# A change to a kernel

A Trainium2 kernel in Tile for eight cores. Each change is traced through the code before it is run; then its result is given, and at the end why.

## The inputs

From the reference program:

~~~python
D_MODEL = 1024
BATCH = 1
SEQ = 1024
DEPTH = 1
PLE_DIM = 256
N_DIFF_HEADS = 8
DIFF_HEAD_DIM = 64
DIFF_V_DIM = 2 * DIFF_HEAD_DIM
N_RET_HEADS = 4
RET_KEY_DIM = 128
RET_VAL_DIM = 2 * RET_KEY_DIM
D_FF = 4 * D_MODEL
Q_BLOCK = 128
RET_CHUNK = 128
EPS = 1e-6
DIFF_QK_W = N_DIFF_HEADS * 2 * DIFF_HEAD_DIM
DIFF_V_W = N_DIFF_HEADS * DIFF_V_DIM
RET_QK_W = N_RET_HEADS * RET_KEY_DIM
RET_V_W = N_RET_HEADS * RET_VAL_DIM
IN_SPLITS = (DIFF_QK_W, DIFF_QK_W, DIFF_V_W,
             RET_QK_W, RET_QK_W, RET_V_W, RET_V_W,
             D_MODEL, D_MODEL)
D_IN = sum(IN_SPLITS)
kernel_name = "hybrid_diffattn_retention_gated_block"
_drawn_inputs = setup_float32
def setup_float32(seed: int = 0) -> dict:
    key = jax.random.key(0)
    ks = jax.random.split(key, 24)
    f32 = jnp.float32
    nrm = lambda k, shape, s: (jax.random.normal(k, shape, f32) * s)
    gain = lambda k, shape: 1.0 + 0.02 * jax.random.normal(k, shape, f32)
    L = DEPTH
    return {
        "x": nrm(ks[0], (BATCH, SEQ, D_MODEL), 1.0),
        "p": nrm(ks[1], (DEPTH, BATCH, SEQ, PLE_DIM), 1.0),
        "g_mix": gain(ks[2], (L, D_MODEL)),
        "w_in": nrm(ks[3], (L, D_MODEL, D_IN), D_MODEL ** -0.5),
        "lam_q1": nrm(ks[4], (L, DIFF_HEAD_DIM), 0.1),
        "lam_k1": nrm(ks[5], (L, DIFF_HEAD_DIM), 0.1),
        "lam_q2": nrm(ks[6], (L, DIFF_HEAD_DIM), 0.1),
        "lam_k2": nrm(ks[7], (L, DIFF_HEAD_DIM), 0.1),
        "g_diff_sub": gain(ks[8], (L, DIFF_V_DIM)),
        "g_ret_sub": gain(ks[9], (L, N_RET_HEADS, RET_VAL_DIM)),
        "w_branch_diff": nrm(ks[10], (L, DIFF_V_W, D_MODEL), DIFF_V_W ** -0.5),
        "w_branch_ret": nrm(ks[11], (L, RET_V_W, D_MODEL), RET_V_W ** -0.5),
        "w_out": nrm(ks[12], (L, D_MODEL, D_MODEL), D_MODEL ** -0.5),
        "g_mlp": gain(ks[13], (L, D_MODEL)),
        "w_ff1": nrm(ks[14], (L, D_MODEL, D_FF), D_MODEL ** -0.5),
        "w_ff2": nrm(ks[15], (L, D_FF, D_MODEL), D_FF ** -0.5),
        "g_ple": gain(ks[16], (L, D_MODEL)),
        "w_ple_gate": nrm(ks[17], (L, D_MODEL, D_MODEL), D_MODEL ** -0.5),
        "w_ple": nrm(ks[18], (L, PLE_DIM, D_MODEL), PLE_DIM ** -0.5),
        "g_final": gain(ks[19], (D_MODEL,)),
    }
def setup_float32(seed=0):
    import zlib
    import numpy as np
    out = dict(_drawn_inputs(seed))
    spreads = {}
    factors = {'g_mix': 2.93,
     'lam_k1': 4.391,
     'lam_q2': 4.605,
     'g_diff_sub': 178.721,
     'g_ret_sub': 75.953,
     'g_mlp': 10.022,
     'g_ple': 200.0,
     'g_final': 22.994,
     'p': 8.0,
     'w_ple_gate': 8.0,
     'w_ple': 8.0}
    for name, (base, spread) in spreads.items():
        noise = np.random.default_rng([zlib.crc32(name.encode()), seed]).standard_normal(out[name].shape)
        drawn = base * np.exp(spread * noise) if base else spread * noise
        out[name] = __import__('jax').numpy.asarray(drawn.astype(out[name].dtype))
    for name, factor in factors.items():
        out[name] = (out[name] * factor).astype(out[name].dtype)
    return out
def setup_inputs():
    return {k: jnp.asarray(v).astype(jnp.bfloat16) for k, v in setup_float32(0).items()}
~~~

## The kernel

This version passes the check below. Lines that stand in the diff are not repeated here, as marked.

~~~python
import numpy as np
from contextlib import ExitStack
import concourse.bass as bass
import concourse.tile as tile
from concourse import mybir
F32 = mybir.dt.float32
F16 = mybir.dt.float16
BF16 = mybir.dt.bfloat16
ACT = mybir.ActivationFunctionType
ALU = mybir.AluOpType
GROUPS = [list(range(8))]
EPS = 1e-6
P = 128
NT = 8
def input_shard_spec():
    return {}
def _tables():
    f = np.float64
    ident = np.eye(P, dtype=np.float16)
    q = np.arange(P)[:, None].astype(f)
    u = np.arange(1024)[None, :].astype(f)
    bias = np.zeros((8, P, 1024), np.float16)
    for h in range(8):
        slope = 2.0 ** (-(h + 1))
        dist = q + 896 - u
# ... lines 26 to 38 stand in the diff
    out = outs[0]
    ident_np, bias_np, dm_np, cst_np = _tables()
    ident_d = nc.inline_tensor(ident_np, name="ident_tab")
    bias_d = nc.inline_tensor(bias_np, name="bias_tab")
    dm_d = nc.inline_tensor(dm_np, name="dm_tab")
    cst_d = nc.inline_tensor(cst_np, name="cst_tab")
    pid = nc.sync.partition_id()
    w_in = ins["w_in"]
# ... lines 47 to 59 stand in the diff
            r = []
            for j in range(src.shape[1] // 512):
                t = slot([P, NT, 512])
# ... lines 63 to 91 stand in the diff
        for t in range(4, 8):
            load_x(t)
        w_sec(wq[:, :, 256:384], pid * 128 + 2048)
        biasT = attn.tile([P, 1024], F16, name="biasT")
        nc.sync.dma_start(out=biasT[:], in_=bias_d[bass.ds(pid, 1), :, :].rearrange("o p f -> p (o f)"))
        lamt = const.tile([P, 4, 64], BF16, name="lamt")
        for j, n in enumerate(("lam_q1", "lam_k1", "lam_q2", "lam_k2")):
            nc.sync.dma_start(out=lamt[:, j, :], in_=ins[n][0, :].partition_broadcast(P))
# ... lines 100 to 112 stand in the diff
        nc.sync.dma_start(out=gcol[:, 0:1], in_=ins["g_diff_sub"][0, :].rearrange("(p o) -> p o", o=1))
        nc.sync.dma_start(
            out=gcol[:, 1:2],
# ... lines 116 to 158 stand in the diff
        kT = attn.tile([P, 1024], F16, name="kT")
# ... lines 160 to 184 stand in the diff
            ps = projT(wq, 1, c)
            nc.scalar.copy(kT[:, cs], ps[:])
            ps = mm.tile([P, 4, P], F32, name="ps", tag="mm")
            for t in range(4):
                for k in range(NT):
# ... lines 190 to 203 stand in the diff
            n = (i + 1) * P
            l2 = small.tile([P, 2], F32, name="l2")
            pexp = []
            for c in range(2):
                sc = big.tile([P, 1024], F32, name="sc", tag="big")
                for n0 in range(0, n, 512):
                    n1 = min(n, n0 + 512)
                    nc.tensor.matmul(sc[:, n0:n1], qz[:, c, i * P:(i + 1) * P], kT[:, n0:n1], start=True, stop=True)
                mx = small.tile([P, 1], F32, name="mx")
                nc.vector.tensor_tensor_reduce(
                    out=sc[:, :n], in0=sc[:, :n], in1=biasT[:, 1024 - n:], scale=-1.0, scalar=3.0e38,
                    op0=ALU.add, op1=ALU.min, accum_out=mx[:])
                pe = attn.tile([P, 1024], F16, name="pe", tag="pe", bufs=4)
                nc.scalar.activation(pe[:, :n], sc[:, :n], ACT.Exp, scale=-1.0, bias=mx[:], accum_out=l2[:, c:c + 1])
                pexp.append(pe)
            return pexp, l2
        def att_out(i, pexp, l2):
            n = (i + 1) * P
            rec = small.tile([P, 2], F32, name="rec")
            nc.vector.reciprocal(rec[:], l2[:])
            p0, p1 = pexp
            nc.vector.tensor_scalar(p0[:, :n], p0[:, :n], rec[:, 0:1], None, ALU.mult)
            nc.vector.tensor_scalar(p1[:, :n], p1[:, :n], rec[:, 1:2], neglam[:], ALU.mult, ALU.mult)
            nc.vector.tensor_tensor(p0[:, :n], p0[:, :n], p1[:, :n], ALU.add)
            aT = attn.tile([P, NT, P], F16, name="aT", tag="aT", bufs=2)
            pa = at.tile([P, NT, P], F16, name="pa", tag="at")
            for k in range(i + 1):
                nc.tensor.transpose(pa[:, k, :], p0[:, k * P:(k + 1) * P], ident[:])
            nc.scalar.copy(aT[:, 0:i + 1, :], pa[:, 0:i + 1, :])
# ... lines 233 to 413 stand in the diff
~~~

## The check

Each version is built for the chip and then run in the instruction-level simulator with its race detector on. The run must end, and the outputs must be finite and agree with the reference within bounds. A version can fail by a data race, a semaphore race, a deadlock, NaN or inf, wrong values, a read of memory that it has not written, or a refusal by the build. The simulator fills memory that was never written with NaN and refuses most reads of bytes that still belong to an earlier tile. Tile gives a tile its slot at its first write; tiles of one tag take their slots in the order in which the code first writes them, while other ready work may be reordered; a deadlock over slots is found when the kernel is built. The race detector takes semaphore waits and drains, with what follows from them, as order. Queue order serves between TensorE's matmuls and transposes, except in the row-tile case below; on another engine it does not order a compute instruction's write after an earlier compute instruction's read, whatever the distance. It also counts as data races, when nothing orders them, two engines on one PSUM bank and 32-partition quadrant, reads included; two matmuls from different row tiles of one tiling mode into one bank and quadrant; and two Pool instructions in which different Q7 cores both read or both write the same 16 partitions, the cores being counted from each operand's start partition. A wait on an engine's compute instruction covers its earlier compute instructions. Most reads of SBUF or PSUM bytes last written under another tensor's name are refused, padding included.

## Change 1, to the kernel above

~~~diff
--- before.py
+++ after.py
@@ -26,13 +26,14 @@
         bias[h] = np.where(dist >= 0, -slope * dist, -60000.0).astype(np.float16)
     m = np.arange(P).astype(f)
     dm = np.zeros((8, P, P), np.float16)
-    cst = np.zeros((8, P, 4), np.float32)
+    cst = np.zeros((8, P, 12), np.float32)
     for c in range(8):
         g = np.log(1.0 - 2.0 ** (-5.0 - (c // 2)))
         dm[c] = np.where(m[None, :] >= m[:, None], np.exp(-g * (m[:, None] + 1)), 0.0)
         cst[c, :, 0] = np.exp(g * (P - 1 - m))
         cst[c, :, 1] = np.exp(g * (m + 1))
         cst[c, :, 2] = np.exp(g * P)
+        cst[c, :, 4 + 2 * (c // 2):6 + 2 * (c // 2)] = 1.0
     return ident, bias, dm, cst
 def kernel(tc, ins, outs):
     nc = tc.nc
@@ -47,13 +48,13 @@
     with ExitStack() as st:
         const = st.enter_context(tc.sbuf_pool(name="const", bufs=1))
         ring = st.enter_context(tc.sbuf_pool(name="ring", bufs=13))
-        work = st.enter_context(tc.sbuf_pool(name="work", bufs=2))
         small = st.enter_context(tc.sbuf_pool(name="small", bufs=4))
         attn_stack = ExitStack()
         attn = attn_stack.enter_context(tc.sbuf_pool(name="attn", bufs=1))
-        big = st.enter_context(tc.psum_pool(name="big", bufs=2))
-        mm = st.enter_context(tc.psum_pool(name="mm", bufs=2))
-        at = st.enter_context(tc.psum_pool(name="at", bufs=2))
+        ps_stack = ExitStack()
+        big = ps_stack.enter_context(tc.psum_pool(name="big", bufs=2))
+        mm = ps_stack.enter_context(tc.psum_pool(name="mm", bufs=2))
+        at = ps_stack.enter_context(tc.psum_pool(name="at", bufs=2))
         def slot(shape, dt=BF16):
             return ring.tile(shape, dt, name="w", tag="w")
         def load_cols(src):
@@ -63,29 +64,24 @@
                 nc.sync.dma_start(out=t[:], in_=src[:, j * 512:(j + 1) * 512].rearrange("(k p) c -> p k c", p=P))
                 r.append(t)
             return r
-        def load_rows(src):
-            r = []
-            for j in range(src.shape[0] // 512):
-                t = slot([P, 4, 1024])
-                nc.sync.dma_start(out=t[:], in_=src[j * 512:(j + 1) * 512, :].rearrange("(k p) c -> p k c", p=P))
-                r.append(t)
-            return r
         def w_sec(dst, off):
             nc.sync.dma_start(
                 out=dst, in_=w_in[0, :, bass.ds(off, P)].rearrange("(k p) c -> p k c", p=P)
             )
         head = pid // 2
-        odd = pid % 2
         ident = const.tile([P, P], F16, name="ident")
-        gmix = attn.tile([P, 1024], BF16, name="gmix")
         xs = [slot([P, 4, 1024]) for _ in range(2)]
         def load_x(t):
             nc.sync.dma_start(out=xs[t // 4][:, t % 4, :], in_=ins["x"][0, t * P:(t + 1) * P, :])
         load_x(0)
+        load_x(1)
+        grow = const.tile([32, P], BF16, name="grow")
         nc.sync.dma_start(out=ident[:], in_=ident_d[:, :])
-        nc.sync.dma_start(out=gmix[:], in_=ins["g_mix"][0, :].partition_broadcast(P))
-        for t in range(1, 4):
-            load_x(t)
+        for j, n in enumerate(("g_mix", "g_mlp", "g_ple", "g_final")):
+            src = ins[n][:] if n == "g_final" else ins[n][0, :]
+            nc.sync.dma_start(out=grow[j * 8:(j + 1) * 8, :], in_=src.rearrange("(k p) -> k p", p=P))
+        load_x(2)
+        load_x(3)
         wq = slot([P, NT, 384])
         w_sec(wq[:, :, 0:128], pid * 128)
         w_sec(wq[:, :, 128:256], pid * 128 + 1024)
@@ -100,13 +96,12 @@
         wr = slot([P, NT, 256])
         w_sec(wr[:, :, 0:128], head * 128 + 3072)
         w_sec(wr[:, :, 128:256], head * 128 + 3584)
-        wv = slot([P, NT, 384])
+        wv = slot([P, NT, 256])
         w_sec(wv[:, :, 0:128], pid * 128 + 4096)
-        w_sec(wv[:, :, 128:256], head * 256 + odd * (-128) + 4224)
-        w_sec(wv[:, :, 256:384], pid * 128 + 5120)
+        w_sec(wv[:, :, 128:256], pid * 128 + 5120)
         dmT = attn.tile([P, P], F16, name="dmT")
         nc.sync.dma_start(out=dmT[:], in_=dm_d[bass.ds(pid, 1), :, :].rearrange("o p f -> p (o f)"))
-        cst = const.tile([P, 4], F32, name="cst")
+        cst = const.tile([P, 12], F32, name="cst")
         nc.sync.dma_start(out=cst[:], in_=cst_d[bass.ds(pid, 1), :, :].rearrange("o p f -> p (o f)"))
         kdec, qdec, cdec = cst[:, 0:1], cst[:, 1:2], cst[:, 2:3]
         gcol = const.tile([P, 2], BF16, name="gcol")
@@ -116,43 +111,51 @@
             in_=ins["g_ret_sub"].rearrange("l h v -> (l h v)")[bass.ds(pid * 128, 128)].rearrange("(p o) -> p o", o=1),
         )
         hT = [ring.tile([P, NT, 512], F16, name="hT", tag="hT", bufs=2) for _ in range(2)]
-        xown = const.tile([P, 1024], BF16, name="xown")
+        xown = attn.tile([P, 1024], BF16, name="xown")
         nc.sync.dma_start(out=xown[:], in_=ins["x"][0, bass.ds(pid * 128, 128), :])
-        pown = const.tile([P, 256], BF16, name="pown")
+        pown = attn.tile([P, 256], BF16, name="pown")
         nc.sync.dma_start(out=pown[:], in_=ins["p"][0, 0, bass.ds(pid * 128, 128), :])
         wga = load_cols(w_in[0, :, 6144:7168])
         wgr = load_cols(w_in[0, :, 7168:8192])
-        wpl = const.tile([P, 2, 1024], BF16, name="wpl")
+        wpl = attn.tile([P, 2, 1024], BF16, name="wpl")
         nc.sync.dma_start(out=wpl[:], in_=ins["w_ple"][0, :, :].rearrange("(k p) c -> p k c", p=P))
         wbr = load_cols(ins["w_branch_ret"][0, :, :])
         wbd = load_cols(ins["w_branch_diff"][0, :, :])
-        gbc = {}
-        for n in ("g_mlp", "g_ple", "g_final"):
-            gbc[n] = const.tile([P, 1024], BF16, name=n)
-            src = ins[n][:] if n == "g_final" else ins[n][0, :]
-            nc.sync.dma_start(out=gbc[n][:], in_=src.partition_broadcast(P))
         wo = load_cols(ins["w_out"][0, :, :])
         wf1 = load_cols(ins["w_ff1"][0, :, :])
-        wf2 = load_rows(ins["w_ff2"][0, :, :])
+        wf2 = {}
+        for b, fh in ((0, 0), (1, 0), (0, 1), (1, 1), (2, 0), (2, 1), (3, 0), (3, 1)):
+            t = wf2[b, fh] = slot([P, 16, 256])
+            nc.sync.dma_start(out=t[:], in_=ins["w_ff2"][0, fh * 2048:(fh + 1) * 2048, b * 256:(b + 1) * 256]
+                              .rearrange("(k p) c -> p k c", p=P))
         wpg = load_cols(ins["w_ple_gate"][0, :, :])
-        mhalf = const.tile([P, 1], F32, name="mhalf")
+        mhalf = const.tile([P, P], F32, name="mhalf")
         nc.vector.memset(mhalf[:], -0.5)
+        ones = const.tile([P, P], BF16, name="ones")
+        nc.vector.memset(ones[:], 1.0)
+        identb = const.tile([P, P], BF16, name="identb")
+        nc.vector.tensor_copy(identb[:], ident[:])
         gc32 = const.tile([P, 2], F32, name="gc32")
         lprod = const.tile([P, 2, 64], F32, name="lprod")
         lsum = const.tile([P, 2], F32, name="lsum")
         lexp = const.tile([P, 2], F32, name="lexp")
         neglam = const.tile([P, 1], F32, name="neglam")
+        gT = const.tile([P, 4, NT], F32, name="gT")
+        pg = at.tile([P, 32], BF16, name="pg", tag="at")
+        nc.tensor.transpose(pg[:], grow[:], identb[0:32, 0:32])
+        nc.vector.tensor_copy(gT[:], pg[:].rearrange("p (j k) -> p j k", k=NT))
+        G_MLP, G_PLE = 1.0 / 16, 1.0 / 256
+        nc.vector.tensor_scalar(gT[:, 1, :], gT[:, 1, :], G_MLP, None, ALU.mult)
+        nc.vector.tensor_scalar(gT[:, 2, :], gT[:, 2, :], G_PLE, None, ALU.mult)
+        nc.vector.tensor_scalar(gT[:, 3, :], gT[:, 3, :], G_PLE, None, ALU.mult)
+        def rstd_to(r, ss, n, scale=1.0):
+            s2 = scale * scale
+            nc.vector.tensor_scalar(r, ss, s2 / n, EPS * s2, ALU.mult, ALU.add)
+            nc.gpsimd.tensor_tensor(r, r, mhalf[:, 0:r.shape[1]], ALU.pow)
         def rstd_of(ss, n, name):
             r = small.tile([P, 1], F32, name=name)
-            nc.vector.tensor_scalar(r[:], ss, 1.0 / n, EPS, ALU.mult, ALU.add)
-            nc.gpsimd.tensor_tensor(r[:], r[:], mhalf[:], ALU.pow)
+            rstd_to(r[:], ss, n)
             return r
-        def transpose8(dst, src):
-            pt = at.tile([P, NT, P], F16, name="pt", tag="at")
-            for k in range(NT):
-                nc.tensor.transpose(pt[:, k, :], src[:, k * P:(k + 1) * P], ident[:])
-            nc.scalar.copy(dst[:, 0:4], pt[:, 0:4])
-            nc.vector.tensor_copy(dst[:, 4:8], pt[:, 4:8])
         qz = attn.tile([P, 2, 1024], F16, name="qz")
         nc.gpsimd.memset(qz[64:128, 0, :], 0.0)
         nc.gpsimd.memset(qz[0:64, 1, :], 0.0)
@@ -160,25 +163,39 @@
         vv = attn.tile([P, NT, P], F16, name="vv")
         qrT = attn.tile([P, 1024], F16, name="qrT")
         krT = attn.tile([P, 1024], F16, name="krT")
-        vr = attn.tile([P, NT, 256], F16, name="vr")
+        vr = attn.tile([P, NT, P], F16, name="vr")
         sil = attn.tile([P, NT, P], F16, name="sil")
+        def normed(xt):
+            sq = attn.tile([P, 1024], BF16, name="sq", tag="sq", bufs=1)
+            ss = small.tile([P, 1], F32, name="ss")
+            nc.scalar.activation(sq[:], xt, ACT.Square, accum_out=ss[:])
+            r = rstd_of(ss[:], 1024, "r")
+            h = attn.tile([P, 1024], F16, name="h", tag="h", bufs=4)
+            nc.vector.tensor_scalar(h[:], xt, r[:], None, ALU.mult)
+            return h
+        def start(c):
+            hs = [normed(xs[c][:, t, :]) for t in range(4)]
+            for k2 in range(4):
+                pool, tag = ((mm, "mm"), (at, "at"))[k2 % 2]
+                pt = pool.tile([P, 2, 512], F16, name="pt", tag=tag)
+                for k in range(2):
+                    for t in range(4):
+                        nc.tensor.transpose(pt[:, k, t * P:(t + 1) * P],
+                                            hs[t][:, (k2 * 2 + k) * P:(k2 * 2 + k + 1) * P], ident[:])
+                for k in range(2):
+                    kk = k2 * 2 + k
+                    if k2 % 2 == 0:
+                        nc.vector.tensor_scalar(hT[c][:, kk, :], pt[:, k, :], gT[:, 0, kk:kk + 1], None, ALU.mult)
+                    else:
+                        nc.scalar.activation(hT[c][:, kk, :], pt[:, k, :], ACT.Copy, scale=gT[:, 0, kk:kk + 1])
         def projT(w, j, c):
             ps = mm.tile([P, 512], F32, name="ps", tag="mm")
             for k in range(NT):
                 nc.tensor.matmul(ps[:], w[:, k, j * P:(j + 1) * P], hT[c][:, k, :],
                                  start=(k == 0), stop=(k == NT - 1))
             return ps
-        for c in range(2):
+        def proj_attn(c):
             cs = slice(c * 512, (c + 1) * 512)
-            for t in range(c * 4, c * 4 + 4):
-                xt = xs[c][:, t % 4, :]
-                sq = work.tile([P, 1024], BF16, name="sq", tag="sq", bufs=1)
-                ss = small.tile([P, 1], F32, name="ss")
-                nc.scalar.activation(sq[:], xt, ACT.Square, accum_out=ss[:])
-                r = rstd_of(ss[:], 1024, "r")
-                h = work.tile([P, 1024], F16, name="h", tag="h")
-                nc.vector.scalar_tensor_tensor(h[:], xt, r[:], gmix[:], ALU.mult, ALU.mult)
-                transpose8(hT[c][:, :, (t % 4) * P:(t % 4 + 1) * P], h)
             ps = projT(wq, 0, c)
             nc.scalar.activation(qz[0:64, 0, cs], ps[0:64, :], ACT.Copy, scale=0.125)
             nc.vector.tensor_scalar(qz[64:128, 1, cs], ps[64:128, :], 0.125, None, ALU.mult)
@@ -190,14 +207,6 @@
                     nc.tensor.matmul(ps[:, t, :], hT[c][:, k, t * P:(t + 1) * P], wq[:, k, 256:384],
                                      start=(k == 0), stop=(k == NT - 1))
             nc.vector.tensor_copy(vv[:, c * 4:c * 4 + 4, :], ps[:])
-        hown = const.tile([P, NT, P], F16, name="hown")
-        nc.vector.tensor_scalar(gc32[:, 0:1], gcol[:, 0:1], 0.8, None, ALU.mult)
-        nc.vector.tensor_copy(gc32[:, 1:2], gcol[:, 1:2])
-        for j in range(2):
-            nc.vector.tensor_tensor(lprod[:, j, :], lamt[:, 2 * j, :], lamt[:, 2 * j + 1, :], ALU.mult)
-        nc.vector.reduce_sum(lsum[:], lprod[:], axis=mybir.AxisListType.X)
-        nc.scalar.activation(lexp[:], lsum[:], ACT.Exp)
-        nc.vector.scalar_tensor_tensor(neglam[:], lexp[:, 1:2], -0.2, lexp[:, 0:1], ALU.add, ALU.subtract)
         yaT = attn.tile([P, NT, P], F16, name="yaT")
         yaA = const.tile([P, NT, P], F16, name="yaA")
         def att_scores(i):
@@ -233,181 +242,281 @@
             po = at.tile([P, P], F32, name="po", tag="at")
             for k in range(i + 1):
                 nc.tensor.matmul(po[:], aT[:, k, :], vv[:, k, :], start=(k == 0), stop=(k == i))
-            sq2 = attn.tile([P, 256], F32, name="sq2", tag="sq2", bufs=2)
+            sq2 = attn.tile([P, P], F32, name="sq2", tag="sq2", bufs=2)
             ss = small.tile([P, 1], F32, name="ss")
-            nc.scalar.activation(sq2[:, 0:128], po[:], ACT.Square, accum_out=ss[:])
+            nc.scalar.activation(sq2[:], po[:], ACT.Square, accum_out=ss[:])
             r = rstd_of(ss[:], 128, "r")
             y16 = attn.tile([P, P], F16, name="y16", tag="y16", bufs=2)
             nc.vector.tensor_scalar(y16[:], po[:], r[:], None, ALU.mult)
             pt = at.tile([P, P], F16, name="pt2", tag="at")
             nc.tensor.transpose(pt[:], y16[:], ident[:])
             nc.scalar.activation(yaT[:, i, :], pt[:], ACT.Copy, scale=gc32[:, 0:1])
-        prev = None
-        for i in range(NT):
-            cur = att_scores(i)
-            if prev is not None:
-                att_out(i - 1, *prev)
-            prev = cur
-        att_out(NT - 1, *prev)
+        pend = []
+        def attention(i):
+            if i < NT:
+                pend.append((i, *att_scores(i)))
+            if i == NT or len(pend) > 1:
+                att_out(*pend.pop(0))
+        yrT = attn.tile([P, NT, P], F16, name="yrT")
+        yrA = const.tile([P, NT, P], F16, name="yrA")
+        R = attn.tile([P, P], F32, name="R")
+        R16 = attn.tile([P, NT, P], F16, name="R16")
+        pos = attn.tile([P, NT, P], F32, name="pos")
+        ssr = attn.tile([P, NT], F32, name="ssr")
+        def proj_ret(c):
+            cs = slice(c * 512, (c + 1) * 512)
+            ps = projT(wr, 0, c)
+            nc.scalar.copy(qrT[:, cs], ps[:])
+            ps = projT(wr, 1, c)
+            nc.scalar.activation(krT[:, cs], ps[:], ACT.Copy, scale=float(128 ** -0.5))
+            for t in range(0, 4, 2):
+                ps = mm.tile([P, 2, 256], F32, name="ps", tag="mm")
+                for j in range(2):
+                    for k in range(NT):
+                        nc.tensor.matmul(ps[:, j, :], hT[c][:, k, (t + j) * P:(t + j + 1) * P], wv[:, k, :],
+                                         start=(k == 0), stop=(k == NT - 1))
+                g = c * 4 + t
+                nc.scalar.copy(vr[:, g:g + 2, :], ps[:, :, 0:128])
+                th = attn.tile([P, 2, P], F32, name="th", tag="th", bufs=2)
+                nc.scalar.activation(th[:], ps[:, :, 128:256], ACT.Tanh, scale=0.5)
+                nc.vector.scalar_tensor_tensor(sil[:, g:g + 2, :], th[:], 1.0, ps[:, :, 128:256], ALU.add, ALU.mult)
+        def retention(c):
+            ps = mm.tile([P, 4, P], F32, name="ps", tag="mm")
+            pk = mm.tile([P, 4, P], F16, name="pk", tag="mm")
+            for j in range(4):
+                cs = slice((c * 4 + j) * P, (c * 4 + j + 1) * P)
+                nc.tensor.matmul(ps[:, j, :], krT[:, cs], qrT[:, cs], start=True, stop=True)
+            for j in range(4):
+                cs = slice((c * 4 + j) * P, (c * 4 + j + 1) * P)
+                nc.tensor.transpose(pk[:, j, :], krT[:, cs], ident[:])
+            s16 = attn.tile([P, 4, P], F16, name="s16", tag="s16", bufs=2)
+            nc.vector.tensor_tensor(s16[:], ps[:], dmT[:].unsqueeze(1).broadcast_to([P, 4, P]), ALU.mult)
+            kd = attn.tile([P, 4, P], F16, name="kd", tag="kd", bufs=2)
+            nc.scalar.activation(kd[:], pk[:], ACT.Copy, scale=kdec)
+            pr = mm.tile([P, 4, P], F32, name="pr", tag="mm")
+            for j in range(4):
+                nc.tensor.matmul(pr[:, j, :], kd[:, j, :], vr[:, c * 4 + j, :], start=True, stop=True)
+            for j in range(4):
+                i = c * 4 + j
+                if i == NT - 1:
+                    break
+                if i == 0:
+                    nc.vector.tensor_copy(R[:], pr[:, 0, :])
+                else:
+                    nc.vector.scalar_tensor_tensor(R[:], R[:], cdec, pr[:, j, :], ALU.mult, ALU.add)
+                nc.gpsimd.tensor_copy(R16[:, i + 1, :], R[:])
+            po = mm.tile([P, 4, P], F32, name="po", tag="mm")
+            for j in range(4):
+                i = c * 4 + j
+                cs = slice(i * P, (i + 1) * P)
+                nc.tensor.matmul(po[:, j, :], s16[:, j, :], vr[:, i, :], start=True, stop=(i == 0))
+                if i > 0:
+                    nc.tensor.matmul(po[:, j, :], qrT[:, cs], R16[:, i, :], start=False, stop=True)
+            nc.scalar.activation(pos[:, c * 4:c * 4 + 4, :], po[:], ACT.Copy, scale=qdec)
+            for j in range(4):
+                i = c * 4 + j
+                sq2 = attn.tile([P, P], F32, name="sq2", tag="sq2", bufs=2)
+                nc.scalar.activation(sq2[:], pos[:, i, :], ACT.Square, accum_out=ssr[:, i:i + 1])
+        def ret_out():
+            ssA = attn.tile([P, 8, NT], F32, name="ssA")
+            with tc.collective(replica_groups=GROUPS, shared_outs=[ssA[:]], sems=1) as cc:
+                (recv,) = cc.sems
+                inc = cc.remote_dma_broadcast_einops(ssA[:], ssr[:], remote_sem=recv, repeat="R p f -> S p R f")
+                cc.wait_inc(recv, inc, acquire=[ssA[:]])
+            ssM = attn.tile([P, NT, 8], F32, name="ssM")
+            nc.vector.tensor_tensor(ssM[:], ssA[:].rearrange("p r f -> p f r"),
+                                    cst[:, 4:12].unsqueeze(1).broadcast_to([P, NT, 8]), ALU.mult)
+            rr = attn.tile([P, NT], F32, name="rr")
+            nc.vector.reduce_sum(rr[:], ssM[:], axis=mybir.AxisListType.X)
+            rstd_to(rr[:], rr[:], 256)
+            y8 = attn.tile([P, NT, P], F16, name="y8")
+            for i in range(NT):
+                nc.vector.scalar_tensor_tensor(y8[:, i, :], pos[:, i, :], rr[:, i:i + 1], sil[:, i, :], ALU.mult, ALU.mult)
+            pt = mm.tile([P, NT, P], F16, name="pt8", tag="mm")
+            for i in range(NT):
+                nc.tensor.transpose(pt[:, i, :], y8[:, i, :], ident[:])
+            nc.scalar.activation(yrT[:], pt[:], ACT.Copy, scale=gc32[:, 1:2])
         def a2a(dst, src):
             with tc.collective(replica_groups=GROUPS, shared_outs=[dst[:]], sems=1) as cc:
                 (recv,) = cc.sems
                 inc = cc.remote_dma_broadcast_einops(dst[:], src[:], remote_sem=recv, rearrange="R p S f -> S p R f")
                 cc.wait_inc(recv, inc, acquire=[dst[:]])
-        for c in range(2):
-            cs = slice(c * 512, (c + 1) * 512)
-            ps = projT(wr, 0, c)
-            nc.scalar.copy(qrT[:, cs], ps[:])
-            ps = projT(wr, 1, c)
-            nc.scalar.activation(krT[:, cs], ps[:], ACT.Copy, scale=float(128 ** -0.5))
-            for t in range(c * 4, c * 4 + 4):
-                ps = mm.tile([P, 512], F32, name="ps", tag="mm")
-                for k in range(NT):
-                    nc.tensor.matmul(ps[:, 0:384], hT[c][:, k, (t % 4) * P:(t % 4 + 1) * P], wv[:, k, :],
-                                     start=(k == 0), stop=(k == NT - 1))
-                nc.scalar.copy(vr[:, t, :], ps[:, 0:256])
-                th = attn.tile([P, P], F32, name="th", tag="th", bufs=2)
-                nc.scalar.activation(th[:], ps[:, 256:384], ACT.Tanh, scale=0.5)
-                nc.vector.tensor_scalar(th[:], th[:], 0.5, 0.5, ALU.mult, ALU.add)
-                nc.vector.tensor_tensor(sil[:, t, :], ps[:, 256:384], th[:], ALU.mult)
-        yrT = attn.tile([P, NT, P], F16, name="yrT")
-        yrA = const.tile([P, NT, P], F16, name="yrA")
-        R = attn.tile([P, 256], F32, name="R")
-        for i in range(NT):
-            cs = slice(i * P, (i + 1) * P)
-            ps = mm.tile([P, P], F32, name="ps", tag="mm")
-            nc.tensor.matmul(ps[:], krT[:, cs], qrT[:, cs], start=True, stop=True)
-            s16 = attn.tile([P, P], F16, name="s16", tag="s16", bufs=2)
-            nc.vector.tensor_tensor(s16[:], ps[:], dmT[:], ALU.mult)
-            po = mm.tile([P, 256], F32, name="po", tag="mm")
-            nc.tensor.matmul(po[:], s16[:], vr[:, i, :], start=True, stop=(i == 0))
-            if i > 0:
-                nc.tensor.matmul(po[:], qrT[:, cs], R16[:], start=False, stop=True)
-            if i < NT - 1:
-                pk = mm.tile([P, P], F16, name="pk", tag="mm")
-                nc.tensor.transpose(pk[:], krT[:, cs], ident[:])
-                kd = attn.tile([P, P], F16, name="kd", tag="kd", bufs=2)
-                nc.scalar.activation(kd[:], pk[:], ACT.Copy, scale=kdec)
-                pr = mm.tile([P, 256], F32, name="pr", tag="mm")
-                nc.tensor.matmul(pr[:], kd[:], vr[:, i, :], start=True, stop=True)
-                if i == 0:
-                    nc.vector.tensor_copy(R[:], pr[:])
-                else:
-                    nc.vector.scalar_tensor_tensor(R[:], R[:], cdec, pr[:], ALU.mult, ALU.add)
-                R16 = attn.tile([P, 256], F16, name="R16", tag="R16", bufs=2)
-                nc.gpsimd.tensor_copy(R16[:], R[:])
-            sq2 = attn.tile([P, 256], F32, name="sq2", tag="sq2", bufs=2)
-            ss = small.tile([P, 1], F32, name="ss")
-            nc.scalar.activation(sq2[:], po[:], ACT.Square, scale=qdec, accum_out=ss[:])
-            r = rstd_of(ss[:], 256, "r")
-            nc.vector.tensor_tensor(r[:], r[:], qdec, ALU.mult)
-            y16 = attn.tile([P, P], F16, name="y16", tag="y16", bufs=2)
-            nc.vector.scalar_tensor_tensor(y16[:], po[:, 0:128], r[:], sil[:, i, :], ALU.mult, ALU.mult)
-            pt = mm.tile([P, P], F16, name="pt2", tag="mm")
-            nc.tensor.transpose(pt[:], y16[:], ident[:])
-            nc.scalar.activation(yrT[:, i, :], pt[:], ACT.Copy, scale=gc32[:, 1:2])
-        xo = work.tile([P, 1024], BF16, name="sq", tag="sq", bufs=1)
-        ss = small.tile([P, 1], F32, name="ss")
-        nc.scalar.activation(xo[:], xown[:], ACT.Square, accum_out=ss[:])
-        r = rstd_of(ss[:], 1024, "r")
-        h = work.tile([P, 1024], F16, name="h", tag="h")
-        nc.vector.scalar_tensor_tensor(h[:], xown[:], r[:], gmix[:], ALU.mult, ALU.mult)
-        transpose8(hown, h)
-        def rowmm(lhs, ws, half, nk=NT):
-            ps = mm.tile([P, 512], F32, name="ps", tag="mm")
-            for k in range(nk):
-                nc.tensor.matmul(ps[:], lhs[:, k, :], ws[half][:, k, :], start=(k == 0), stop=(k == nk - 1))
-            return ps
-        sg = const.tile([P, 2, 1024], F16, name="sg")
-        for j, w in enumerate((wga, wgr)):
+        start(0)
+        proj_attn(0)
+        start(1)
+        nc.vector.tensor_scalar(gc32[:, 0:1], gcol[:, 0:1], 0.8, None, ALU.mult)
+        nc.vector.tensor_scalar(gc32[:, 1:2], gcol[:, 1:2], 0.5, None, ALU.mult)
+        for j in range(2):
+            nc.vector.tensor_tensor(lprod[:, j, :], lamt[:, 2 * j, :], lamt[:, 2 * j + 1, :], ALU.mult)
+        nc.vector.reduce_sum(lsum[:], lprod[:], axis=mybir.AxisListType.X)
+        nc.scalar.activation(lexp[:], lsum[:], ACT.Exp)
+        nc.vector.scalar_tensor_tensor(neglam[:], lexp[:, 1:2], -0.2, lexp[:, 0:1], ALU.add, ALU.subtract)
+        attention(0)
+        attention(1)
+        proj_attn(1)
+        attention(2)
+        attention(3)
+        proj_ret(0)
+        retention(0)
+        attention(4)
+        proj_ret(1)
+        attention(5)
+        retention(1)
+        attention(6)
+        ret_out()
+        a2a(yrA, yrT)
+        attention(7)
+        attention(8)
+        a2a(yaA, yaT)
+        xT = const.tile([P, NT, P], BF16, name="xT")
+        pt = at.tile([P, NT, P], BF16, name="ptx", tag="at")
+        for k in range(NT):
+            nc.tensor.transpose(pt[:, k, :], xown[:, k * P:(k + 1) * P], identb[:])
+        nc.vector.tensor_copy(xT[:], pt[:])
+        h = normed(xown[:])
+        pt = at.tile([P, NT, P], F16, name="pth", tag="at")
+        for k in range(NT):
+            nc.tensor.transpose(pt[:, k, :], h[:, k * P:(k + 1) * P], ident[:])
+        hown = attn.tile([P, NT, P], F16, name="hown")
+        xg = const.tile([P, NT, P], F32, name="xg")
+        nc.vector.tensor_tensor(hown[:], pt[:], gT[:, 0, :].unsqueeze(2).broadcast_to([P, NT, P]), ALU.mult)
+        nc.gpsimd.tensor_tensor(xg[:], xT[:], gT[:, 1, :].unsqueeze(2).broadcast_to([P, NT, P]), ALU.mult)
+        sg = const.tile([P, 2, NT, P], F16, name="sg")
+        for a, w in enumerate((wga, wgr)):
             for hf in range(2):
-                ps = rowmm(hown, w, hf)
-                d = sg[:, j, hf * 512:(hf + 1) * 512]
+                ps = mm.tile([P, 4, P], F32, name="ps", tag="mm")
+                for j in range(4):
+                    for k in range(NT):
+                        nc.tensor.matmul(ps[:, j, :], w[hf][:, k, j * P:(j + 1) * P], hown[:, k, :],
+                                         start=(k == 0), stop=(k == NT - 1))
+                d = sg[:, a, hf * 4:hf * 4 + 4, :]
                 nc.scalar.activation(d, ps[:], ACT.Tanh, scale=0.5)
                 nc.vector.tensor_scalar(d, d, 0.5, 0.5, ALU.mult, ALU.add)
-        pp = const.tile([P, 1024], F32, name="pp")
-        p16 = const.tile([P, 256], F16, name="p16")
+        p16 = attn.tile([P, 256], F16, name="p16")
         nc.vector.tensor_copy(p16[:], pown[:])
         ppt = mm.tile([P, 2, P], F16, name="ppt", tag="mm")
         for k in range(2):
             nc.tensor.transpose(ppt[:, k, :], p16[:, k * P:(k + 1) * P], ident[:])
-        pT = const.tile([P, 2, P], F16, name="pT")
+        pT = attn.tile([P, 2, P], F16, name="pT")
         nc.vector.tensor_copy(pT[:], ppt[:])
+        hp = const.tile([P, NT, P], F32, name="hp")
         for hf in range(2):
-            ps = rowmm(pT, [wpl[:, :, 0:512], wpl[:, :, 512:1024]], hf, nk=2)
-            nc.scalar.copy(pp[:, hf * 512:(hf + 1) * 512], ps[:])
-        a2a(yaA, yaT)
-        a2a(yrA, yrT)
+            ps = mm.tile([P, 4, P], F32, name="ps", tag="mm")
+            for j in range(4):
+                n = hf * 4 + j
+                for k in range(2):
+                    nc.tensor.matmul(ps[:, j, :], wpl[:, k, n * P:(n + 1) * P], pT[:, k, :], start=(k == 0), stop=(k == 1))
+            nc.scalar.activation(hp[:, hf * 4:hf * 4 + 4, :], ps[:], ACT.Copy, scale=0.5)
+        ps_stack.close()
         attn_stack.close()
         late = st.enter_context(tc.sbuf_pool(name="late", bufs=1, reuse_waits="tile"))
-        mixed = late.tile([P, 1024], F32, name="mixed")
-        m16 = late.tile([P, 1024], F16, name="m16")
-        for hf in range(2):
-            s = slice(hf * 512, (hf + 1) * 512)
-            ps = rowmm(yaA, wbd, hf)
-            nc.vector.tensor_tensor(mixed[:, s], ps[:], sg[:, 0, s], ALU.mult)
-        for hf in range(2):
-            s = slice(hf * 512, (hf + 1) * 512)
-            ps = rowmm(yrA, wbr, hf)
-            tmp = late.tile([P, 512], F32, name="tmp", tag="tmp", bufs=2)
-            nc.vector.tensor_tensor(tmp[:], ps[:], sg[:, 1, s], ALU.mult)
-            nc.vector.tensor_tensor(m16[:, s], tmp[:], mixed[:, s], ALU.add)
-        rowT = late.tile([P, NT, P], F16, name="rowT")
-        transpose8(rowT, m16)
-        x1 = late.tile([P, 1024], F32, name="x1")
-        for hf in range(2):
-            s = slice(hf * 512, (hf + 1) * 512)
-            ps = rowmm(rowT, wo, hf)
-            nc.vector.tensor_tensor(x1[:, s], ps[:], xown[:, s], ALU.add)
-        def norm_rows(dst, src, g):
-            sq = work.tile([P, 1024], BF16, name="sq", tag="sq", bufs=1)
-            ss = small.tile([P, 1], F32, name="ss")
-            nc.scalar.activation(sq[:], src[:], ACT.Square, accum_out=ss[:])
-            r = rstd_of(ss[:], 1024, "r")
-            nc.vector.scalar_tensor_tensor(dst[:], src[:], r[:], gbc[g][:], ALU.mult, ALU.mult)
-        h2 = work.tile([P, 1024], F16, name="h", tag="h")
-        norm_rows(h2, x1, "g_mlp")
-        h2T = late.tile([P, NT, P], F16, name="h2T")
-        transpose8(h2T, h2)
+        rp = st.enter_context(tc.psum_pool(name="rp", bufs=8, reuse_waits="tile"))
+        def bank():
+            return rp.tile([P, 512], F32, name="b", tag="b")
+        def stage(w, rhs, evict, ks=6):
+            pss = [bank() for _ in range(4)]
+            for lo, hi in ((0, ks), (ks, NT)):
+                for n in range(4):
+                    for k in range(lo, hi):
+                        nc.tensor.matmul(pss[n][:, 0:P], w[0][:, k, n * P:(n + 1) * P], rhs[:, k, :],
+                                         start=(k == 0), stop=(k == NT - 1))
+                    if hi == NT:
+                        evict(n, pss[n][:, 0:P])
+            for n in range(4, 8):
+                ps = bank()
+                for k in range(NT):
+                    nc.tensor.matmul(ps[:, 0:P], w[1][:, k, (n - 4) * P:(n - 3) * P], rhs[:, k, :],
+                                     start=(k == 0), stop=(k == NT - 1))
+                evict(n, ps[:, 0:P])
+        mr = late.tile([P, NT, P], F32, name="mr")
+        m16 = late.tile([P, NT, P], F16, name="m16")
+        def ev_ret(n, ps):
+            nc.vector.tensor_tensor(mr[:, n, :], ps, sg[:, 1, n, :], ALU.mult)
+        def ev_diff(n, ps):
+            t = late.tile([P, P], F32, name="t", tag="t", bufs=3)
+            nc.vector.tensor_tensor(t[:], ps, sg[:, 0, n, :], ALU.mult)
+            nc.vector.tensor_tensor(m16[:, n, :], t[:], mr[:, n, :], ALU.add)
+        stage(wbr, yrA, ev_ret)
+        stage(wbd, yaA, ev_diff)
+        x1T = late.tile([P, NT, P], F32, name="x1T")
+        x1g = late.tile([P, NT, P], F16, name="x1g")
+        ss1 = bank()
+        def ssq_add(acc, src, n):
+            sq = late.tile([P, P], BF16, name="sqb", tag="sqb", bufs=3)
+            nc.scalar.activation(sq[:], src, ACT.Square)
+            nc.tensor.matmul(acc, ones[:], sq[:], start=(n == 0), stop=(n == NT - 1))
+        def ev_out(n, ps):
+            nc.vector.scalar_tensor_tensor(x1g[:, n, :], ps, gT[:, 1, n:n + 1], xg[:, n, :], ALU.mult, ALU.add)
+            nc.vector.tensor_tensor(x1T[:, n, :], ps, xT[:, n, :], ALU.add)
+            ssq_add(ss1[:, 0:P], x1T[:, n, :], n)
+        stage(wo, m16, ev_out)
+        r1 = late.tile([P, P], F32, name="r1")
+        rstd_to(r1[:], ss1[:, 0:P], 1024, G_MLP)
         fT = late.tile([P, 32, P], F16, name="fT")
+        r1b = r1[:].unsqueeze(1).broadcast_to([P, 4, P])
+        def ev_ff1(b, ps):
+            u = late.tile([P, 4, P], F32, name="u", tag="u", bufs=2)
+            nc.vector.tensor_tensor(u[:], ps[:].rearrange("p (j r) -> p j r", j=4), r1b, ALU.mult)
+            nc.vector.scalar_tensor_tensor(fT[:, b * 4:b * 4 + 4, :], u[:], 0.0, u[:], ALU.max, ALU.mult)
         for b in range(8):
-            ps = mm.tile([P, 4, P], F32, name="ps", tag="mm")
+            ps = bank()
             for j in range(4):
                 for k in range(NT):
-                    nc.tensor.matmul(ps[:, j, :], wf1[b][:, k, j * P:(j + 1) * P], h2T[:, k, :],
+                    nc.tensor.matmul(ps[:, j * P:(j + 1) * P], wf1[b][:, k, j * P:(j + 1) * P], x1g[:, k, :],
                                      start=(k == 0), stop=(k == NT - 1))
-            rl = late.tile([P, 4, P], F32, name="rl", tag="rl", bufs=2)
-            nc.scalar.activation(rl[:], ps[:], ACT.Relu)
-            nc.vector.tensor_tensor(fT[:, b * 4:b * 4 + 4, :], rl[:], rl[:], ALU.mult)
-        x2 = late.tile([P, 1024], F32, name="x2")
-        px = big.tile([P, 2, 512], F32, name="px", tag="big")
-        for f in range(32):
-            for hf in range(2):
-                nc.tensor.matmul(px[:, hf, :], fT[:, f, :], wf2[f // 4][:, f % 4, hf * 512:(hf + 1) * 512],
-                                 start=(f == 0), stop=(f == 31))
-        for hf in range(2):
-            s = slice(hf * 512, (hf + 1) * 512)
-            nc.vector.tensor_tensor(x2[:, s], px[:, hf, :], x1[:, s], ALU.add)
-        h3 = work.tile([P, 1024], F16, name="h", tag="h")
-        norm_rows(h3, x2, "g_ple")
-        h3T = late.tile([P, NT, P], F16, name="h3T")
-        transpose8(h3T, h3)
-        x3 = late.tile([P, 1024], F32, name="x3")
-        for hf in range(2):
-            s = slice(hf * 512, (hf + 1) * 512)
-            ps = rowmm(h3T, wpg, hf)
-            gt = late.tile([P, 512], F32, name="gt", tag="tmp", bufs=2)
-            nc.scalar.activation(gt[:], ps[:], ACT.Tanh, scale=0.5)
-            nc.vector.tensor_scalar(gt[:], gt[:], 0.5, 0.5, ALU.mult, ALU.add)
-            nc.vector.tensor_tensor(gt[:], gt[:], pp[:, s], ALU.mult)
-            nc.vector.tensor_tensor(x3[:, s], gt[:], x2[:, s], ALU.add)
-        yo = late.tile([P, 1024], BF16, name="yo")
-        norm_rows(yo, x3, "g_final")
+            ev_ff1(b, ps)
+        x2T = late.tile([P, NT, P], F32, name="x2T")
+        x2g = late.tile([P, NT, P], F16, name="x2g")
+        ss2 = bank()
+        def ev_ff2(n, ps):
+            nc.vector.tensor_tensor(x2T[:, n, :], ps, x1T[:, n, :], ALU.add)
+            nc.vector.tensor_scalar(x2g[:, n, :], x2T[:, n, :], gT[:, 2, n:n + 1], None, ALU.mult)
+            ssq_add(ss2[:, 0:P], x2T[:, n, :], n)
+        def ff2_half(ps, n, fh):
+            w = wf2[n // 2, fh]
+            for f in range(16):
+                nc.tensor.matmul(ps[:, 0:P], w[:, f, (n % 2) * P:(n % 2 + 1) * P], fT[:, fh * 16 + f, :],
+                                 start=(fh == 0 and f == 0), stop=(fh == 1 and f == 15))
+        pss = [bank() for _ in range(4)]
+        for fh in range(2):
+            for n in range(4):
+                ff2_half(pss[n], n, fh)
+                if fh:
+                    ev_ff2(n, pss[n][:, 0:P])
+        for n in range(4, 8):
+            ps = bank()
+            ff2_half(ps, n, 0)
+            ff2_half(ps, n, 1)
+            ev_ff2(n, ps[:, 0:P])
+        r2 = late.tile([P, P], F32, name="r2")
+        rstd_to(r2[:], ss2[:, 0:P], 1024, G_PLE)
+        x3g = late.tile([P, NT, P], F16, name="x3g")
+        ss3 = bank()
+        pts = [rp.tile([P, 4, P], F16, name="pt3", tag="b") for _ in range(2)]
+        nc.vector.tensor_tensor(x2T[:], x2T[:], hp[:], ALU.add)
+        def ev_ple(n, ps):
+            u = late.tile([P, P], F32, name="gu", tag="t", bufs=3)
+            nc.vector.tensor_tensor(u[:], ps, r2[:], ALU.mult)
+            nc.scalar.activation(u[:], u[:], ACT.Tanh, scale=0.5)
+            nc.vector.tensor_tensor(u[:], u[:], hp[:, n, :], ALU.mult)
+            x3 = late.tile([P, P], F32, name="x3", tag="x3", bufs=3)
+            nc.vector.tensor_tensor(x3[:], u[:], x2T[:, n, :], ALU.add)
+            sq = late.tile([P, P], BF16, name="sqb", tag="sqb", bufs=3)
+            nc.scalar.activation(sq[:], x3[:], ACT.Square)
+            nc.tensor.matmul(ss3[:, 0:1], sq[:], ones[:, 0:1], start=(n == 0), stop=(n == NT - 1))
+            nc.gpsimd.tensor_scalar(x3g[:, n, :], x3[:], gT[:, 3, n:n + 1], None, ALU.mult)
+            nc.tensor.transpose(pts[n // 4][:, n % 4, :], x3g[:, n, :], ident[:])
+        stage(wpg, x2g, ev_ple)
+        r3 = late.tile([P, 1], F32, name="r3")
+        rstd_to(r3[:], ss3[:, 0:1], 1024, G_PLE)
+        yo = [late.tile([P, 512], BF16, name=f"yo{i}") for i in range(2)]
+        nc.scalar.activation(yo[0][:], pts[0][:].rearrange("p j r -> p (j r)"), ACT.Copy, scale=r3[:])
+        nc.vector.tensor_scalar(yo[1][:], pts[1][:].rearrange("p j r -> p (j r)"), r3[:], None, ALU.mult)
         every = [ring.tile([P, NT, 512], BF16, name="every", tag="hT", bufs=2) for _ in range(2)]
         with tc.collective(replica_groups=GROUPS, shared_outs=[e[:] for e in every], sems=2) as cc:
             for hf in range(2):
                 inc = cc.remote_dma_broadcast_einops(
-                    every[hf][:], yo[:, hf * 512:(hf + 1) * 512], remote_sem=cc.sems[hf], repeat="R p f -> S p R f")
+                    every[hf][:], yo[hf][:], remote_sem=cc.sems[hf], repeat="R p f -> S p R f")
                 cc.wait_inc(cc.sems[hf], inc, acquire=[every[hf][:]])
         for hf in range(2):
             nc.sync.dma_start(out=out[0, :, hf * 512:(hf + 1) * 512].rearrange("(r p) f -> p r f", p=P), in_=every[hf][:])
~~~

### Trace

1. The diff, hunk by hunk.
 - `cst` grows to 12 columns; columns 4..11 are a head mask.
 - Pool `work` goes; the PSUM pools move to `ps_stack`.
 - `load_rows` and `gmix` go; `grow` [32,128] takes four gain vectors.
 - `wv` shrinks to 256 columns.
 - `xown`, `pown` and `wpl` move to `attn`; `wf2` is reblocked; `mhalf` widens; `ones`, `identb`, `gT`, `pg` and `rstd_to` arrive.
 - `vr` shrinks; `normed`, `start` and `proj_attn` arrive.
 - Retention is batched by four; `ret_out` adds a collective into `ssA`; calls interleave.
 - Gates and PLE are transposed; `xT`, `xg` and `hp` arrive.
 - After both stacks close, `late` and `rp` (8 banks) carry a transposed tail.

2. Gains. `grow[j * 8:(j + 1) * 8, :]` takes 8 rows of 128 for j=0..3, so all 32 partitions are written before `nc.tensor.transpose(pg[:], grow[:], identb[0:32, 0:32])`. Column j*8+k of `pg` holds gain j at k*128+p, and the rearrange to (j k) gives `gT[:, j, k]`. Input, identity and output are all BF16, with an even count at unit step. This closes.

3. Column offsets. The sections start at 4096 (retention v) and 5120 (gate). Head pid//2, half pid%2 is 256*(pid//2)+128*(pid%2) = pid*128, which is the new offset. Each core now holds one half of the head's values, so the norm needs both. For pid 5, c//2=2 and columns 8 and 9 of `cst` are 1.0, namely ranks 4 and 5. `ssM` multiplies by `cst[:, 4:12]` and the reduction runs over r. `rstd_to(rr[:], rr[:], 256)` fits. The mask is right.

4. Retention in PSUM. `po[:, j, :]` has four groups in one 2 KiB bank. Does group j+1's start clear bits that group j still needs? Group j issues its start and its `R16` matmul before j+1 starts, all on TensorE into one tile. The Trainium skill's PSUM page says matmul writes land in issue order, so j is finished when the clear comes. For i=0 there is one matmul with stop. For i=4, `R16[:, 4]` was written at c=0, j=3. For i=7 the break skips `R16[:, 8]`. `R16[:, 0]` is never read.

5. Slots of `mm`, two banks. `ps` and `pk` are written first. `pr` needs the slot of `ps`, freed after `s16`, or that of `pk`, freed after `kd`; `po` can take the other. `po`'s second matmul needs `R16`, whose producer reads `pr`, already resident. No circle forms.

6. `start(c)`. Four `h` tiles live in four slots and all are read by each k2. `pt` is [P,2,512] F16, 2 KiB, one bank. The second `start` reuses `h` slots once the first one's transposes end. `hT[c]` gets kk 0..7 in full. Even k2 leaves by VectorE, odd by ScalarE, so one engine reads each bank.

7. Attention order. `attention(0)` only appends; `attention(1)` appends and emits 0; `attention(8)` emits 7. Scores 0 to 3 need columns up to 512, written by `proj_attn(0)`; 4 onward follow `proj_attn(1)`. Closed.

8. `rp`, eight banks. In `stage(wo, ...)` four `pss` are first written, then `ss1` at n=0, then one tile each for n=4..7. In the last stage four `pss`, `ss3` and two `pts` make seven, with freed slots for the rest. In these two stages each accumulating sum has its own bank; `ss1` starts at n=0 and stops at n=7. The ks=6 split keeps each group's start at k=0 only, bank by bank.

9. Scaling. `rstd_to(..., G_MLP)` gives 16*rstd against a gain over 16; the 1/256 pairs cancel likewise. `sil` is twice silu and `gc32[:, 1:2]` carries 0.5. `hp` is half the PLE product, so x2 + hp + tanh*hp is x2 plus the gated product. fT[fh*16+f] meets w_ff2 row fh*2048+f*128+p. Magnitudes of a few thousand at most fit F16.

10. Engine rules. GpSimd reads only SBUF in `xg`, `x3g`, `R16` and the pow. VectorE instructions take one PSUM tensor each. Narrow writes to PSUM come only from transposes. Closed.

11. Weight ring. Two x tiles, `wq`, `wr`, `wv` and eight column blocks fill 13 slots. `wf1`'s last loads wait for tiles used after the exchange, as slots free; ready work can go ahead of them, and the exchange does not read those loads.

12. Space per partition. `work` frees 6144 bytes, but `attn` grows.
 - Ring: 13*8192 + 2*8192 = 122880.
 - `const`: ident, grow, lamt, cst and gcol 1076; mhalf, ones and identb 1024; gc32 to neglam 540; gT 128; yaA, yrA and xT 6144; xg, sg and hp 12288. Sum 21200.
 - `attn`: biasT, dmT, xown, pown and wpl 8960; qz, kT, vv, qrT, krT, vr and sil 16384; sq 2048; h 8192; yaT 2048; pe 8192; aT 4096; sq2 1024; y16 512; yrT 2048; R 512; R16 2048; pos 4096; ssr 32; s16, kd and th 6144; ssA, ssM and rr 544; y8 2048; hown 2048; p16 and pT 1024. Sum 72000.
 - Together 216080, plus the few small columns.

13. Against the limit. The Trainium skill's SBUF page gives 224 KiB active less 16 KiB descriptor scratch, about 208 KiB, or 212992 bytes. The sum is 3088 bytes above that before `small`. Is it consistent with the earlier version? That one comes to const 29492, work 6144, ring 122880 and attn 45824, so 204340, which fits. `late` opens only after `attn_stack.close()`, so it does not relieve the peak: ring, const, small and attn coexist. The excess stands unless the scratch is not reserved for this kernel, which issues no `dma_start` from GpSimd in the printed lines.

14. Weighing. Arithmetic, ordering and slots hold. The riskiest new access otherwise is the remote write into `ssA`, closed by `cc.wait_inc(recv, inc, acquire=[ssA[:]])`. The one fault found is the SBUF total, met at the build ahead of any run. The forecast is a refusal for space, with doubt over whether the 16 KiB is withheld.

Verdict before the run: the build refuses it (chance of passing: 42 in 100).

### Result

The version was refused by the build.

~~~text
ValueError: Not enough space for pool "attn" with 70.3125 kb per partition, max_allocated=0 in MemoryType.SB. There was 66.375 kb per partition left
Pool allocated at kernel.py:63
~~~

## Trying a fix

Steps 12 and 13 found this. The 70.3125 kb of `attn` are the 72000 bytes that step 12 counts; 66.375 kb left are 67968, so 4032 bytes must go. `y8` and `hown`, 2048 bytes each, can share the four `h` slots, idle after `start(1)`.

~~~diff
--- before.py
+++ after.py
@@ -330,5 +330,5 @@
             nc.vector.reduce_sum(rr[:], ssM[:], axis=mybir.AxisListType.X)
             rstd_to(rr[:], rr[:], 256)
-            y8 = attn.tile([P, NT, P], F16, name="y8")
+            y8 = attn.tile([P, NT, P], F16, name="y8", tag="h", bufs=4)
             for i in range(NT):
                 nc.vector.scalar_tensor_tensor(y8[:, i, :], pos[:, i, :], rr[:, i:i + 1], sil[:, i, :], ALU.mult, ALU.mult)
@@ -378,5 +378,5 @@
         for k in range(NT):
             nc.tensor.transpose(pt[:, k, :], h[:, k * P:(k + 1) * P], ident[:])
-        hown = attn.tile([P, NT, P], F16, name="hown")
+        hown = attn.tile([P, NT, P], F16, name="hown", tag="h", bufs=4)
         xg = const.tile([P, NT, P], F32, name="xg")
         nc.vector.tensor_tensor(hown[:], pt[:], gT[:, 0, :].unsqueeze(2).broadcast_to([P, NT, P]), ALU.mult)
~~~

`attn` falls by 4096 to 67904 bytes, 64 under the space left. `y8`, the last `h` and `hown` follow the eight `h` tiles and take slots freed by the transposes of `start(1)`; both new users are written in full before they are read, and neither feeds `ssr`. No circle arises. The thin margin holds because the total matches the message exactly. Faults in the collective or the tail, which the refusal hid, remain the main risk. Chance of passing: 77 in 100.

The patched version passed the check.

The run confirms that the pools with the shared slots fit and that all checked outputs hold; the patched version was not run on a chip. The patch cures the fault, as the bytes are really shared. "idle after `start(1)`" is false: `h = normed(xown[:])` uses one again. Given up is some freedom of order: that `h` and `hown` are now first written after `y8`, which waits for `ssA`. No second place needs mending.

## Why change 1 failed

A pool must fit in the bytes left per partition beside every pool that is open with it, as the build's message shows. Before the change `attn` took 45824 bytes and `const`, `work`, `ring` and `attn` together 204340 before `small`, so they fitted; the gains from `work` and `const` did not cover the growth of `attn`.

On a chip. The build refuses this version, so no program exists and nothing reaches a chip.

The trace in hindsight. Steps 12 and 13 decided it: the items listed for `attn` add up exactly, and 21200 and 204340 recount correctly. Step 11 holds in code order: five slots (the two x tiles, `wq`, `wr` and `wv`) are last used before the exchanges, `wo` takes two and `wf1` three, and the other five `wf1` loads wait for the four gate tiles and one branch tile, all used after them.

The doubt over the 16 KiB scratch is settled: 144080 counted plus 67968 left is 212048, within about 208 KiB, the rest being mostly `small` and padding (not itemised by any message). Without the reserve about 16 KiB more would have been left. "Magnitudes of a few thousand at most" in step 9 was an estimate without working. The trace named no second fault, and the run of the patched version showed none.

To carry over. When a change adds tiles to a pool, moves them there or enlarges them, add, over all pools open together, the bytes of each tag's largest tile times its buffers, and compare the sum with about 208 KiB per partition; removing another pool does not show that the total shrank.
